# A change to a kernel

A Trainium2 kernel in Tile. Each change is traced through the code before it is run; then its result is given, and at the end why.

## The inputs

From the reference program:

~~~python
D_MODEL = 1024
BATCH = 1
SEQ = 256
DEPTH = 2
CHUNK = 64
N_META = 16
EPS = 1e-6
GLA_HEADS = 4
GLA_DV = D_MODEL // 2 // GLA_HEADS
GLA_DK = GLA_DV // 2
GLA_LOWRANK = 16
GLA_TAU = 16.0
FOX_DH = 64
FOX_HEADS = D_MODEL // 2 // FOX_DH
Q_BLOCK = 128
FORGET_BIAS_INIT = 4.0
D_FF = 128 * (-(-8 * D_MODEL // (3 * 128)))
CONV_W = 3
GLA_WIDTH = GLA_HEADS * GLA_DV
FOX_WIDTH = FOX_HEADS * FOX_DH
MIX_WIDTH = GLA_WIDTH + FOX_WIDTH
IN_SIZES = (GLA_HEADS * GLA_DK, GLA_HEADS * GLA_DK, GLA_WIDTH, GLA_WIDTH, GLA_LOWRANK,
            FOX_WIDTH, FOX_WIDTH, FOX_WIDTH, FOX_HEADS)
N_IN = sum(IN_SIZES)
DEPTH_2 = 1
ATTN_HEADS = 8
ATTN_KV_HEADS = 2
ATTN_HEAD_DIM = 64
Q_PER_KV = ATTN_HEADS // ATTN_KV_HEADS
WINDOW = 128
ATTN_BLOCK = WINDOW
ATTN_WIDTH = ATTN_HEADS * ATTN_HEAD_DIM
KV_WIDTH = ATTN_KV_HEADS * ATTN_HEAD_DIM
HGRN_HEADS = 4
HGRN_KEY_DIM = 128
HGRN_VAL_DIM = 128
HGRN_WIDTH = HGRN_HEADS * HGRN_VAL_DIM
HGRN_KEY_WIDTH = HGRN_HEADS * HGRN_KEY_DIM
def setup_inputs(seed=0):
    out = dict(first_inputs(seed))
    for name, value in second_inputs(seed + 1).items():
        if name != "x":
            out[name + "_2"] = value
    return out
def setup_inputs(seed=0):
    import zlib
    import numpy as np
    out = dict(_drawn_inputs(seed))
    spreads = {}
    factors = {'gla_norm': 2.797,
     'ln1_pre_2': 4.45,
     'ln1_post_2': 8.0,
     'ln2_post_2': 36.013,
     'attn_sinks_2': 21.648,
     'attn_out_norm_2': 5.398,
     'hgrn_lb_2': 8.0,
     'hgrn_out_norm_2': 8.0,
     'b_router_group_2': 3.673,
     'b_router_expert_2': 6.757}
    for name, (base, spread) in spreads.items():
        noise = np.random.default_rng([zlib.crc32(name.encode()), seed]).standard_normal(out[name].shape)
        drawn = base * np.exp(spread * noise) if base else spread * noise
        out[name] = __import__('jax').numpy.asarray(drawn.astype(out[name].dtype))
    for name, factor in factors.items():
        out[name] = (out[name] * factor).astype(out[name].dtype)
    return out
~~~

## The kernel

This version passes the check below. Parts that the changes do not touch are left out, as marked.

~~~python
from contextlib import ExitStack
import concourse.bass as bass
import concourse.tile as tile
from concourse import mybir
from concourse._compat import with_exitstack
F32 = mybir.dt.float32
F32R = mybir.dt.float32r
BF = mybir.dt.bfloat16
I32 = mybir.dt.int32
U32 = mybir.dt.uint32
AF = mybir.ActivationFunctionType
OP = mybir.AluOpType
AX = mybir.AxisListType
PSUM = bass.MemoryType.PSUM
NEG = -1e30
NT = 272
NM = 16
EPS = 1e-6
@with_exitstack
def kernel_body(ctx: ExitStack, tc: tile.TileContext, a: dict, out: bass.AP, dump=None):
    nc = tc.nc
    ctx.enter_context(tc.manual_schedule())
    pe, act, dve, pool, sp = nc.tensor, nc.scalar, nc.vector, nc.gpsimd, nc.sync
    def sb_pool(name, side="left", scope=ctx, **kw):
        return scope.enter_context(tc.tile_pool(name=name, bufs=1, side=side, **kw))
    const = sb_pool("const")
    state = sb_pool("state")
    small = sb_pool("small")
    ring = sb_pool("ring")
    ps_scope = ctx.enter_context(ExitStack())
    ps = ps_scope.enter_context(tc.tile_pool(name="ps", bufs=1, space=PSUM))
    split_scope = ctx.enter_context(ExitStack())
    xp = sb_pool("xp", "right", split_scope)
    split = sb_pool("split", "right", split_scope)
    slots_scope = ctx.enter_context(ExitStack())
    const1 = sb_pool("const1", "right", slots_scope)
    slots = sb_pool("slots", "right", slots_scope)
    def bank(tag, bufs, shape=(128, 512), dtype=F32):
        return ps.tile(list(shape), dtype, name=tag, tag=tag, bufs=bufs)
    def mm_bank(shape=(128, NT)):
        return bank("mm", 2, shape)
    def at_bank(shape=(128, 512)):
        return bank("at", 2, shape)
    def lg_bank(shape=(128, 512)):
        return bank("lg", 2, shape)
    def slot(tag, bufs, dtype=F32, n=NT, name=None):
        return slots.tile([128, n], dtype, name=name or tag, tag=tag, bufs=bufs)
    def sm(shape, name, bufs=2, dtype=F32):
        return small.tile(list(shape), dtype, name=name, tag=name, bufs=bufs)
    RING = 5
    def raw_tile(pl=ring, bufs=RING, tag="raw"):
        return pl.tile([128, 2048], F32, name="raw", tag=tag, bufs=bufs)
    ones = const1.tile([128, NT], BF)
    pool.memset(ones, 1.0)
    jp = const1.tile([128, 128], F32)
    pool.iota(jp, pattern=[[1, 128]], base=0, channel_multiplier=-1, allow_small_or_imprecise_dtypes=True)
    xmeta = raw_tile()[:16, :1024]
    xtok = raw_tile().rearrange("p (i d) -> p i d", i=2)
    def x_load(c):
        for i in range(2):
            cs = slice(c * 512, c * 512 + 512)
            sp.dma_start(xtok[:, i, cs], a["x"][0, i * 128:(i + 1) * 128, cs])
    x_load(0)
    act.dma_start(xmeta, a["meta_tokens"])
    where = {}
    groups = [["attn_norm", "b_alpha"], ["ffn_norm", "gla_norm", "fox_norm", "final_norm", "c_2", "b_ada_2"],
              ["ln1_pre_2", "ln1_post_2", "ln2_pre_2", "ln2_post_2", "attn_out_norm_2", "hgrn_lb_2",
               "hgrn_out_norm_2"]]
    vrow, vcol, nrow, vdma = [], [], [], [[], [], []]
    for g, names in enumerate(groups):
        r = slots.tile([128, NT], F32, name="vrow", tag="tmp", bufs=8)
        n = 0
        for name in names:
            v = a[name].rearrange("(k p) -> k p", p=128) if len(a[name].shape) == 1 else \
                a[name].rearrange("l (k p) -> (l k) p", p=128)
            m = v.shape[0]
            vdma[g].append((r[n:n + m, :128], v))
            where[name] = (g, n, m)
            n += m
        vrow.append(r), nrow.append(n)
        vcol.append(const.tile([128, n], F32, name="vcol%d" % g))
    for o, v in vdma[0]:
        act.dma_start(o, v)
    ready = const.tile([128, 1], F32)
    dve.memset(ready, 0.0)
    act.activation(ready, ready, AF.Copy)
    w_au = const1.tile([16, 2, 256], F32)
    act.dma_start(w_au, a["w_alpha_up"].rearrange("l r c -> r l c"))
    bfor = const.tile([128, 2], F32)
    dve.memset(bfor, 0.0)
    for g in (32, 64, 96):
        act.dma_start(bfor[g:g + 8, :], a["b_forget"].rearrange("l h -> h l"))
    W = {"q": [], "next": 0, "tiles": {}, "from": {}}
    def wsm_load(l, eng):
        wsm = slots.tile([128, 8, 128], F32, name="wsm", tag="wsm", bufs=1)
        (pool if l else dve).memset(wsm, 0.0)
        wl = a["w_in"][l].rearrange("(k p) m -> p k m", p=128)
        eng.dma_start(wsm[:, :, 0:16], wl[:, :, 1536:1552])
        eng.dma_start(wsm[:, :, 32:40], wl[:, :, 3088:3096])
        W["tiles"][l, "sm"] = wsm
    def wsm_copy(l):
        wsm = W["tiles"][l, "sm"]
        for g in (64, 96):
            dve.tensor_copy(wsm[:, :, g:g + 8], wsm[:, :, 32:40])
    ident = const.tile([128, 128], F32)
    dve.tensor_scalar(ident, jp, 0.0, None, op0=OP.is_equal)
    invd = const.tile([128, 1], F32)
    dve.memset(invd, 1.0 / 1024)
    nhalf = const.tile([128, 16], F32)
    dve.memset(nhalf, -0.5)
    def to_cols(g):
        pt = at_bank((128, 128))
        n = nrow[g]
        pe.transpose(pt[:, 0:n], vrow[g][:n, :128], ident[:n, :n])
        act.activation(vcol[g], pt[:, :n], AF.Copy)
    def cols(name):
        g, r0, n = where[name]
        return vcol[g][:, r0:r0 + n]
    def col(name, i):
        return cols(name)[:, i:i + 1]
    def stream_add(key, shape, ap):
        W["q"].append((key, shape, ap))
    def stream_load(pl):
        if W["next"] == len(W["q"]):
            return
        key, shape, ap = W["q"][W["next"]]
        if callable(ap):
            ap = ap()
        t = raw_tile(*pl)
        n = 1
        for s in shape:
            n *= s
        v = t[:, :n]
        if len(shape) == 2:
            v = v.rearrange("p (k m) -> p k m", k=shape[0])
        if W["next"] == 0:
            sp.dma_start(v[:, 0:4, 0:128], ap[:, 0:4, 0:128])
            x_load(1)
            sp.dma_start(v[:, 4:8, 0:128], ap[:, 4:8, 0:128])
            sp.dma_start(v[:, :, 128:256], ap[:, :, 128:256])
        else:
            step = 256 if W["next"] == len(W["q"]) - 1 else shape[-1]
            for c in range(0, shape[-1], step):
                sp.dma_start(v[..., c:c + step], ap[..., c:c + step])
        W["tiles"][key] = v
        W["from"][key] = pl
        W["next"] += 1
    def stream_done(key):
        del W["tiles"][key]
        stream_load(W["from"].pop(key))
    def add_cols(key, w, c0, n=256):
        stream_add(key, (w.shape[0] // 128, n), w[:, c0:c0 + n].rearrange("(k p) m -> p k m", p=128))
    P = {"seq": [], "next": 0, "out": {}, "half": [], "used": 0, "pool": 4, "cap": 1 << 30}
    LA, SPLITS = 3, 4
    def piece_add(key, half):
        P["seq"].append((key, half))
    def piece_high(limit):
        while P["next"] < min(len(P["seq"]), limit, P["cap"]):
# ... lines 159 to 174 left out
            wh = split.tile([128, 8, 128], F32R, name="wh", tag="wh", bufs=SPLITS)[:, :kk]
# ... lines 176 to 179 left out
    def piece_low():
        for i, key, half, kk, srcs, wh in P["half"]:
            wl = split.tile([128, 8, 128], F32R, name="wl", tag="wl", bufs=SPLITS)[:, :kk]
# ... lines 183 to 192 left out
    def piece_take(ahead=LA):
        i = P["used"]
        P["used"] += 1
        piece_high(i + ahead if ahead < LA else i + 1 + LA)
        piece_low()
        return P["out"].pop(i)
    def piece_mm(po, piece, x, ks, tsl, first, last, off=0, late=False):
        wh, wl = piece
        n = len(ks)
        for j, k in enumerate(ks):
            xh, xl = x[k]
            f, e = first and j == 0, last and j == n - 1
            pe.matmul(po, wh[:, k - off], xh[:, tsl], start=f, stop=False)
            pe.matmul(po, wh[:, k - off], xl[:, tsl], start=False, stop=False)
            if not late:
                pe.matmul(po, wl[:, k - off], xh[:, tsl], start=False, stop=e)
        for j, k in enumerate(ks if late else ()):
            pe.matmul(po, wl[:, k - off], x[k][0][:, tsl], start=False, stop=last and j == n - 1)
    IN_TILES = [("fv0", 2576), ("fv1", 2832), ("fq0", 1552), ("fk0", 2064), ("fq1", 1808), ("fk1", 2320),
                ("gk", 256), ("gv0", 512), ("gv1", 768), ("gq", 0), ("gr0", 1024), ("gr1", 1280)]
    w_ada = a["w_ada_2"][0]
    def add_ada(g, k):
        stream_add(("ada", g, k), (2048,), w_ada[k * 128:(k + 1) * 128, g * 2048:(g + 1) * 2048])
# ... lines 216 to 237 left out
            for g, (k0, kn) in enumerate(((0, 8), (8, 8), (16, 6))):
                if l == 1 and j * 3 + g < 8:
                    add_ada(2, j * 3 + g)
                add_cols((l, "d", j, g), a["w_down"][l][k0 * 128:(k0 + kn) * 128], j * 256)
                piece_add((l, "d", j, g), 0), piece_add((l, "d", j, g), 1)
    w_in2, w_out2 = a["w_in_2"][0], a["w_out_2"][0]
    for j in (5, 6, 2, 0, 1, 3, 4, 7, 8, 9, 10):
        add_cols((2, "i", j), w_in2, j * 256)
        if j == 1:
            for m in range(4):
                piece_add((2, "q", m), 0)
        elif j != 0:
            piece_add((2, "i", j), 0), piece_add((2, "i", j), 1)
    for j in range(4):
        stream_add((2, "o", j), (2, 1024), w_out2[j * 256:(j + 1) * 256].rearrange("(k p) m -> p k m", p=128))
        piece_add((2, "o", j), 0), piece_add((2, "o", j), 1)
    FIXED, WIDE = 8, 12
    GROUPS = [(x, x + 1) for x in range(0, FIXED, 2)]
    for n, x in enumerate(range(WIDE, 32, 4)):
        GROUPS.append(tuple(range(x, x + 4)))
        if FIXED + 2 * n < WIDE:
            GROUPS.append((FIXED + 2 * n, FIXED + 2 * n + 1))
    def expert_src(n, x):
        w = a["w_exp_%s_2" % n][0]
        if x < FIXED:
            return w[x].rearrange("(k p) m -> p k m", p=128)
        def src():
            e = nc.values_load(W["order"][0:1, x - FIXED:x - FIXED + 1], engines=[mybir.EngineType.SP], min_val=FIXED,
                               max_val=31)
            return w.rearrange("e (k p) m -> e p k m", p=128)[bass.ds(e, 1)].rearrange("e p k m -> (e p) k m")
        return src
    for group in GROUPS:
        for n in ("gate", "up", "down"):
            for x in group:
                stream_add((3, n, x), (8, 256) if n != "down" else (2, 1024), expert_src(n, x))
    R1 = (ring, RING)
    for i in range(RING - 2):
        stream_load(R1)
        if i == 0:
            wsm_load(0, sp)
        if i == 1:
            for o, v in vdma[1] + vdma[2]:
                sp.dma_start(o, v)
    hT = state.tile([128, 8, NT], F32)
    def xslot(tag):
        return xp.tile([128, NT], F32R, name=tag, tag=tag, bufs=8)
    def split_x(src, g, n=NT):
        xh, xl = xslot("xh"), xslot("xl")
        act.activation(xh[:, :n], src, AF.Copy, scale=g)
        dve.scalar_tensor_tensor(xl[:, :n], src, g, xh[:, :n].bitcast(F32), op0=OP.mult, op1=OP.subtract)
        return xh, xl
    def sq_acc(acc, src, first):
        if first:
            act.activation(acc, src, AF.Square)
        else:
            sq = slot("tmp", 8)[:, :acc.shape[1]]
            act.activation(sq, src, AF.Square)
            dve.tensor_tensor(acc, acc, sq, op=OP.add)
    def rms_cols(acc, n):
        offs = [0, 128, n - 128] if n > 256 else [0, 128]
        m = len(offs)
        pm = at_bank((128, m))
        for i, o in enumerate(offs):
            pe.matmul(pm[:, i:i + 1], acc[:, o:o + 128], invd, start=True, stop=True)
        xx, r3 = sm((128, 3), "xx"), sm((128, 3), "r3")
        dve.tensor_scalar(xx[:, :m], pm, EPS, None, op0=OP.add)
        pool.tensor_tensor(r3[:, :m], xx[:, :m], nhalf[:, :m], op=OP.pow)
        return r3, offs
    def spread(r3, offs, n, pl=None):
        pr = at_bank((128, n))
        for i, o in enumerate(offs):
            pe.transpose(pr[:, o:o + 128], r3[:, i:i + 1].to_broadcast([128, 128]), ident)
        rbc = (pl or slots).tile([128, NT], F32, name="rbc", tag="rbc", bufs=1 if pl else 2)
        act.activation(rbc[:, :n], pr, AF.Copy)
        return rbc
    warm = at_bank((128, NT))
    for _ in range(16):
        pe.matmul(warm, ones[:, 0:128], ones, start=True, stop=True)
    to_cols(0)
    acc = slot("acc", 2)
    ALL = slice(0, NT)
    xs = []
    pts = []
    def x_copy(k):
        if k % 2:
            act.activation(hT[:, k], pts[k], AF.Copy)
        else:
            dve.tensor_copy(hT[:, k], pts[k])
    key, half = P["seq"][0]
    v = W["tiles"][key][:, :, 0:128]
    wh = split.tile([128, 8, 128], F32R, name="wh", tag="wh", bufs=SPLITS)
    P["half"].append((0, key, half, 8, [(slice(0, 128), v)], wh))
    P["next"] = 1
    for k in range(8):
# ... lines 332 to 336 left out
        xh, xl = xslot("xh"), xslot("xl")
        g = col("attn_norm", k)
        act.activation(xh, pt, AF.Copy, scale=g)
        dve.scalar_tensor_tensor(xl, pt, g, xh.bitcast(F32), op0=OP.mult, op1=OP.subtract)
# ... lines 341 to 344 left out
        if k in (2, 3):
            x_copy(k - 2)
    piece_low()
    piece_high(2)
    for k in range(2, 8):
        x_copy(k)
    piece_low()
    wsm_copy(0)
    for _ in range(2):
        stream_load(R1)
    def squares():
        for g in range(2):
            sq = slots.tile([128, 4, NT], F32, name="sq", tag=("fvt", "gvt")[g], bufs=1)
            act.activation(sq, hT[:, 4 * g:4 * g + 4], AF.Square)
            ac = slot("tmp", 8) if g else acc
            dve.tensor_reduce(ac, sq.rearrange("p k t -> p t k"), axis=AX.X, op=OP.add)
        dve.tensor_tensor(acc, acc, ac, op=OP.add)
    identb = const.tile([128, 128], BF)
    before = const.tile([128, 128], BF)
    onesb = const.tile([128, 128], BF)
    cmask = const1.tile([128, 128], BF)
    eqs = const1.tile([128, 4, 8], F32)
    nsel = const1.tile([128, 8, 128], BF)
    reset = const1.tile([128, NT], BF)
    cb = const1.tile([128, NT], BF)
    ccol = const1.tile([128, 4, 88], F32)
    ccolf = ccol.rearrange("p a b -> p (a b)")
    hgla = const.tile([128, 8], F32)
    def conv_col(l, j, c):
        o = (l * 3 + j) * 44 + c
        return ccolf[:, o:o + 1]
    def conv_bias(l, c):
        o = 264 + l * 44 + c
        return ccolf[:, o:o + 1]
    modT = const.tile([128, 48], F32)
    gains = const.tile([128, 4, 8], F32)
    shp = const.tile([128, 8, 2, 2], F32R)
    lt = const.tile([128, 5, 4], F32)
    sink = const.tile([128, 2, 8], F32)
    hgain = const.tile([128, 4], F32)
    crep = const1.tile([128, 8, 32], F32)
    ada_ps = {}
    def late_setup():
        to_cols(1), to_cols(2)
        pool.memset(reset, 1.0)
        pool.memset(reset[:, 0:1], 0.0)
        pool.memset(reset[:, 16:272:64], 0.0)
        pool.memset(cb, 0.0)
        iq = eqs[:, 3]
        pool.iota(iq, pattern=[[1, 8]], base=0, channel_multiplier=-1, allow_small_or_imprecise_dtypes=True)
        yield
        dve.tensor_scalar(identb, jp, 0.0, None, op0=OP.is_equal)
        dve.tensor_scalar(before, jp, 0.0, None, op0=OP.is_gt)
        pool.memset(onesb, 1.0)
        dve.tensor_scalar(cmask, jp, 0.0, NEG, op0=OP.is_gt, op1=OP.mult)
        for i in range(3):
            dve.tensor_scalar(eqs[:, i], iq, -32.0 * (i + 1), -1.0, op0=OP.is_equal, op1=OP.mult)
        yield
        dve.tensor_tensor(eqs[:, 0], eqs[:, 0], eqs[:, 1], op=OP.add)
        dve.tensor_tensor(eqs[:, 0], eqs[:, 0], eqs[:, 2], op=OP.add)
        dve.tensor_copy(nsel, eqs[:, 0, :, None].to_broadcast([128, 8, 128]))
        yield
    def later_setup():
        crow = slots.tile([88, 4, 128], F32, name="crow", tag="gob", bufs=2)
        cw = a["conv_w"].rearrange("l j (c p) -> (l j c) p", p=128)
        for i in range(3):
            sp.dma_start(crow[:, i], cw[i * 88:(i + 1) * 88])
        sp.dma_start(sink[:, 0], a["attn_sinks_2"].to_broadcast([128, 8]))
        sp.dma_start(crow[:, 3], a["conv_b"].rearrange("l (c p) -> (l c) p", p=128))
        for _ in range(3):
            yield
        pt = at_bank((128, 4, 88))
        for i in range(4):
            pe.transpose(pt[:, i], crow[:, i], ident[:88, :88])
        act.activation(ccol, pt, AF.Copy)
        yield
        dve.tensor_scalar(hgla, cols("gla_norm"), 0.5, None, op0=OP.mult)
        lbr = cols("hgrn_lb_2")
        dve.tensor_tensor(lt[:, 0], lbr[:, 0:4], lbr[:, 4:8], op=OP.max)
        dve.tensor_tensor(lt[:, 1], lbr[:, 0:4], lt[:, 0], op=OP.subtract)
        dve.tensor_tensor(lt[:, 2], lbr[:, 4:8], lt[:, 0], op=OP.subtract)
        yield
        th = sm((128, 8), "silu_c")
        act.activation(th, cols("c_2"), AF.Exp, scale=-1.0)
        act.activation(lt[:, 1:3], lt[:, 1:3], AF.Exp)
        yield
        dve.tensor_scalar(th, th, 1.0, None, op0=OP.add)
        dve.reciprocal(th, th)
        dve.tensor_tensor(th, th, cols("c_2"), op=OP.mult)
        dve.tensor_copy(crep, th[:, :, None].to_broadcast([128, 8, 32]))
        yield
# ... lines 436 to 442 left out
    def ada_step(g, k):
        if k == 0:
            ada_ps[g] = bank("o0", 1)
        w = W["tiles"][("ada", g, k)]
        for b in range(4):
            pe.matmul(ada_ps[g][32 * b:32 * b + 32, :], crep[:, k], w[:, b * 512:(b + 1) * 512],
                      start=k == 0, stop=k == 7, skip_group_check=True)
        stream_done(("ada", g, k))
        if k == 7:
            ada_ps[g, "m"] = slots.tile([128, 512], F32, name="mods", tag="osq", bufs=1)
            act.activation(ada_ps[g, "m"], ada_ps[g], AF.Copy)
    def ada_end(g):
        m = ada_ps[g, "m"]
        pt = at_bank((128, 4, 128))
        for s_ in range(4):
            pe.transpose(pt[:, s_], m[:, s_ * 128:(s_ + 1) * 128], ident)
        dve.tensor_tensor(modT[:, g * 16:(g + 1) * 16].rearrange("p (b s) -> p s b", b=4), pt[:, :, 0:128:32],
                          cols("b_ada_2")[:, g * 16:(g + 1) * 16].rearrange("p (b s) -> p s b", b=4), op=OP.add)
    def mod(i):
        return modT[:, i * 8:(i + 1) * 8]
# ... lines 463 to 465 left out
    def at(d, fn, *args, first=False):
        q = later.setdefault(now[0] + d, [])
        q.insert(0 if first else len(q), (fn, args))
    def tick(fill=True):
        now[0] += 1
        if fill:
            piece_high(P["used"] + 1 + LA)
        for fn, args in later.pop(now[0], []):
            fn(*args)
        if fill:
            piece_low()
    def flush():
        while later:
            tick(False)
    def pump(n=1):
        for _ in range(n):
            for g in list(live):
                try:
                    next(g)
                except StopIteration:
                    live.remove(g)
    def token_major(tag, chunks, meta_bank=at_bank):
        vt = slots.tile([128, 2, 512], F32, name=tag, tag=tag, bufs=1)
        vm = slots.tile([16, 512], F32, name=tag + "m", tag=tag + "m", bufs=1)
# ... lines 490 to 503 left out
    for l in range(2):
# ... lines 505 to 507 left out
        def fox_v():
            while "B" not in qkv:
                yield
            qkv["fvt"] = token_major("fvt", qkv["fv"], lg_bank)
            yield
        def fox():
            fvt, fvm = qkv["fvt"]
            o_t = [bank("o%d" % i, 1, (128, 8, 64)) for i in range(2)]
            den = [slots.tile([128, 8], F32, name="den", tag="den%d" % i, bufs=1) for i in range(3)]
# ... lines 517 to 534 left out
            def turn(j, i):
                for p in range(2):
# ... lines 537 to 543 left out
                    pT = slots.tile([128, 384], F32, name="pT", tag="pT", bufs=3)
# ... lines 545 to 547 left out
            def pv(j, i):
                for p in range(2):
                    h = 2 * j + p
                    pT = st.pop((h, i))
                    hs = slice(h * 64, h * 64 + 64)
                    pe.matmul(o_t[i][:, h], pT[:16, 0:128], fvm[:, hs], start=True, stop=False)
                    for b in range(i + 1):
                        pe.matmul(o_t[i][:, h], pT[:, 128 + b * 128:256 + b * 128], fvt[:, b, hs],
                                  start=False, stop=b == i)
            def norm(i):
                n = 16 if i == 2 else 128
                o = o_t[i]
                sq = slots.tile([128, 512], F32, name="osq", tag="osq", bufs=1)
                act.activation(sq[:n], o.rearrange("p a b -> p (a b)"), AF.Square)
                f = slots.tile([128, 4, 8], F32, name="nf", tag="nf", bufs=2)
# ... lines 563 to 570 left out
            def norm2(i, n, o, f):
                obs[i] = slots.tile([128, 8, 64], F32, name="ob", tag="ob", bufs=3)
                dve.tensor_tensor(obs[i][:n], o, f[:n, 3, :, None].to_broadcast([n, 8, 64]), op=OP.mult)
            lgs = []
            o_t.append(None)
            def meta1():
# ... lines 577 to 584 left out
                e = slots.tile([16, 8, 16], F32, name="em", tag="em", bufs=1)
# ... lines 586 to 592 left out
            def meta2(e):
                pt = at_bank((16, 8, 16))
                for h in range(8):
                    pe.transpose(pt[:, h], e[:, h], ident[:16, :16])
                pm = slots.tile([16, 8, 16], F32, name="pm", tag="pm", bufs=1)
                act.activation(pm, pt, AF.Copy)
                return pm
            def meta3(pm):
                o_t[2] = lg_bank((16, 8, 64))
                for h in range(8):
                    pe.matmul(o_t[2][:, h], pm[:, h], fvm[:, h * 64:h * 64 + 64], start=True, stop=True)
            todo = [(j, i) for j in range(4) for i in (0, 1)]
            nf = {}
            def meta():
                em = meta1()
                yield
                yield
                pm = meta2(em)
                yield
                meta3(pm)
                nf[2] = norm(2)
                yield
                yield
                yield
                norm2(2, *nf[2])
            for s in range(len(todo) + 8):
# ... lines 619 to 634 left out
                if s >= len(todo) + 6:
                    while obs[2] is None:
                        yield
                    for c in (0, 1) if s == len(todo) + 6 else (2, 3):
# ... lines 639 to 643 left out
                        mh, ml = slot("big", 44, F32R), slot("big", 44, F32R)
                        g = col("fox_norm", l * 4 + c)
                        act.activation(mh, pt, AF.Copy, scale=g)
                        dve.scalar_tensor_tensor(ml, pt, g, mh.bitcast(F32), op0=OP.mult, op1=OP.subtract)
                        mix[4 + c] = (mh, ml)
                yield
        def gla_k():
            Bc = qkv["B"]
            dB = [slot("big", 44, name="dB") for _ in range(2)]
            dec = slots.tile([128, 2, 4], F32, name="dec", tag="dec", bufs=2)
# ... lines 654 to 667 left out
            kdm = slots.tile([16, 256], F32, name="kdm", tag="osqm", bufs=1)
# ... lines 669 to 680 left out
        def gla_s():
# ... lines 682 to 686 left out
            S = [slot("big", 44, name="S")[:, :256].rearrange("p (a b) -> p a b", a=2) for c in range(5)]
# ... lines 688 to 706 left out
        def gla_o():
# ... lines 708 to 711 left out
            for par in range(2):
# ... lines 713 to 722 left out
                sq = slots.tile([128, 512], F32, name="osq", tag="osq", bufs=1)
                sqm = slots.tile([16, 256], F32, name="osqm", tag="osqm", bufs=1)
                act.activation(sq, po.rearrange("p a b c -> p (a b c)"), AF.Square)
                act.activation(sqm, pm.rearrange("p a b -> p (a b)"), AF.Square)
                ob = slots.tile([128, 4, 128], F32, name="gob", tag="gob", bufs=2)
                obm = slots.tile([16, 2, 128], F32, name="gobm", tag="obm", bufs=2)
                dve.tensor_copy(ob, po.rearrange("p a b c -> p (a b) c"))
                act.copy(obm, pm)
                f = slots.tile([128, 2, 6], F32, name="gf", tag="gf", bufs=2)
# ... lines 732 to 743 left out
        def gla_out(c):
            ob, obm = qkv["gob"][c % 2]
            pt = at_bank((128, NT))
            pe.transpose(pt[:, 0:16], obm[:, c // 2], ident[:16, :16])
            for i in range(2):
                pe.transpose(pt[:, 16 + i * 128:144 + i * 128], ob[:, i * 2 + c // 2], ident)
            t = slot("tmp", 8)
            dve.scalar_tensor_tensor(t, pt, hgla[:, l * 4 + c:l * 4 + c + 1], qkv["gr"][c], op0=OP.mult, op1=OP.mult)
            mh, ml = slot("big", 44, F32R), slot("big", 44, F32R)
            act.activation(mh, t, AF.Copy)
            at(1, lambda: dve.tensor_tensor(ml, t, mh.bitcast(F32), op=OP.subtract))
            mix[c] = (mh, ml)
        pj = {}
        def narrow():
            ps_ = at_bank((128, NT))
            piece_mm(ps_, piece_take(), xs, range(8), ALL, True, True)
            return ps_
# ... lines 761 to 763 left out
        zz = slots.tile([128, 3, NT], F32, name="zz", tag="gvt", bufs=1)
        ez = slots.tile([128, 3, NT], F32, name="ez", tag="fvt", bufs=1)
        def log_gates():
            gates = slot("big", 44, name="gates")
            dve.tensor_tensor(gates, psm, pj["rbc"], op=OP.mult)
            yield
            act.activation(zz[:, 2], gates, AF.Identity, bias=bfor[:, l:l + 1])
            for p in range(2):
                pz = at_bank((128, NT))
                pe.matmul(pz, w_au[:, l, p * 128:(p + 1) * 128], gates[:16], start=True, stop=True)
                act.activation(zz[:, p], pz, AF.Identity, bias=col("b_alpha", l * 2 + p))
            act.activation(ez, zz, AF.Abs)
            yield
            act.activation(ez, ez, AF.Exp, scale=-1.0)
            yield
            act.activation(ez, ez, AF.Ln, bias=1.0)
            yield
            dve.scalar_tensor_tensor(zz, zz, 0.0, ez, op0=OP.min, op1=OP.subtract)
            yield
            cs = slot("big", 44, name="cs")
            dve.tensor_tensor_scan(cs, ones, zz[:, 2], 0.0, op0=OP.mult, op1=OP.add)
            Bc = [slot("big", 44, name="Bc") for _ in range(2)]
            for p in range(2):
                dve.tensor_tensor_scan(Bc[p], reset, zz[:, p], 0.0, op0=OP.mult, op1=OP.add)
            qkv["B"] = Bc
            yield
            p1 = slot("tmp", 8, BF, name="p1")
            dve.tensor_copy(p1, cs)
            dve.tensor_copy(cb[32:40], p1[32:40])
            dve.tensor_tensor(cs, cs, p1, op=OP.subtract)
            yield
            p2 = slot("tmp", 8, BF, name="p2")
            dve.tensor_copy(p2, cs)
            dve.tensor_copy(cb[64:72], p2[64:72])
            dve.tensor_tensor(cs, cs, p2, op=OP.subtract)
            dve.tensor_copy(cb[96:104], cs[96:104])
            qkv["cb"] = 1
            yield
        def gr_out(t):
            th = slot("tmp", 8, name="th")
            act.activation(th, t, AF.Tanh, scale=0.5)
            at(1, gr_out2, t, th)
        def gr_out2(t, th):
            dve.scalar_tensor_tensor(t, th, 1.0, t, op0=OP.add, op1=OP.mult)
            qkv["grn"] = qkv.get("grn", 0) + 1
        def gla_outs():
            for c in range(4):
                while "gob" not in qkv or qkv.get("grn", 0) <= c:
                    yield
                gla_out(c)
                yield
        def in_out(n, po, t):
            if n[1] == "q":
                dve.scalar_tensor_tensor(t, po, 0.125, pj["rbc"], op0=OP.mult, op1=OP.mult)
            else:
                dve.tensor_tensor(t, po, pj["rbc"], op=OP.mult)
            if n[:2] == "gr":
                gr_out(t)
        u = 0
        for n, _ in IN_TILES:
            for half in range(2):
                tick()
                po = mm_bank() if u > (0 if l else 1) else lg_bank((128, NT))
                piece = piece_take()
                if l == 0 and u == 0:
                    piece_mm(po, piece, xs, range(8), ALL, True, True, late=True)
                    squares()
                else:
                    piece_mm(po, piece, xs, range(4), ALL, True, False)
                    if u >= (9 if l else 4):
                        pump()
                    piece_mm(po, piece, xs, range(4, 8), ALL, False, True)
                    if l == 0 and u == 2:
                        r3, offs = rms_cols(acc, NT)
                if u == (0 if l else 2):
                    if l == 0:
                        psm = narrow()
                    pj["rbc"] = spread(r3, offs, NT)
                    live.append(log_gates())
                if l == 0 and u == 3:
                    live.append(late_setup())
                if l == 0 and u == 12:
                    live.append(later_setup())
                t = slot("big", 44, name="pj")
                at(1 if l else max(1, 3 - u), in_out, n, po, t, first=l or u > 2)
                qkv.setdefault(n[:2], []).append(t)
                pump()
                for m, g in (("fv1", fox_v), ("fk0", fox), ("gk", gla_k), ("gv1", gla_s), ("gq", gla_o)):
                    if (n, half) == (m, 1):
                        at(2, lambda g=g: live.append(g()))
                u += 1
        live.append(gla_outs())
        NN = NT - T0
        TT = slice(T0, NT)
        acc = slot("acc", 2)
        xn = [None] * 8
        def out_1(m, po):
            dve.tensor_tensor(hT[:, m, T0:], hT[:, m, T0:], po, op=OP.add)
            xh, xl = xslot("xh"), xslot("xl")
            g = col("ffn_norm", l * 8 + m)
            act.activation(xh[:, :NN], hT[:, m, T0:], AF.Copy, scale=g)
            sq = acc if m == 0 else slot("tmp", 8)
            act.activation(sq[:, :NN], hT[:, m, T0:], AF.Square)
            xn[m] = xh, xl
            at(1, out_2, m, xh, xl, g, sq)
        def out_2(m, xh, xl, g, sq):
            dve.scalar_tensor_tensor(xl[:, :NN], hT[:, m, T0:], g, xh[:, :NN].bitcast(F32), op0=OP.mult,
                                     op1=OP.subtract)
            if m:
                dve.tensor_tensor(acc[:, :NN], acc[:, :NN], sq[:, :NN], op=OP.add)
        pos = {}
        for j, half in ((0, 0), (1, 0), (0, 1), (1, 1), (2, 0), (2, 1), (3, 0), (3, 1)):
            tick()
            ks = (0, 1, 2, 3) if half else (4, 5, 6, 7)
            while any(mix[k] is None for k in ks):
                pump()
                tick()
            piece = [w.rearrange("p (a b) c -> p a (b c)", b=2) for w in piece_take()]
            for h in range(2):
                m = 2 * j + h
# ... lines 884 to 892 left out
        NO = NN - D0
# ... lines 894 to 896 left out
        def conv_1(po, c, st):
            if c < 22 and c % 2 == 0:
                n = "fvt" if (c // 2) % 2 else "gvt"
                st["cv"] = slots.tile([128, 4, NT], F32, name="cv", tag=n, bufs=1)
            hs = slot("tmp", 8, name="hs")
            dve.tensor_tensor(hs[:, :NN], po, fl["rbc"][:, :NN], op=OP.mult)
            t = st["cv"][:, (c // 22) * 2 + c % 2, :NO]
            act.activation(t, hs[:, D0:NN], AF.Identity, bias=conv_bias(l, c), scale=conv_col(l, 2, c))
            st[c] = t
            at(1, conv_2, hs, t, c, st)
        def conv_2(hs, t, c, st):
            for j in (1, 0):
                s = 2 - j
                if D0:
                    o, i = t, hs[:, D0 - s:NN - s]
                else:
                    o, i = t[:, s:], hs[:, 0:NO - s]
                dve.scalar_tensor_tensor(o, i, conv_col(l, j, c), o, op0=OP.mult, op1=OP.add)
            if c >= 22:
                at(1, conv_3, t, c, st)
        def conv_3(t, c, st):
            act.activation(t, t, AF.Silu)
            at(1, conv_4, t, c, st)
        def conv_4(g, c, st):
            u = st.pop(c - 22)
            dve.tensor_tensor(u, u, g, op=OP.mult)
            mh, ml = slot("big", 44, F32R), slot("big", 44, F32R)
            act.activation(mh[:, :NO], u, AF.Copy)
            hid.append((mh, ml))
            at(1, lambda: dve.tensor_tensor(ml[:, :NO], u, mh[:, :NO].bitcast(F32), op=OP.subtract))
# ... lines 927 to 953 left out
        else:
            acc2 = slot("acc", 2)
            dve.scalar_tensor_tensor(gains[:, 0], mod(1), 1.0, cols("ln1_pre_2"), op0=OP.add, op1=OP.mult)
            dve.tensor_tensor(gains[:, 0], gains[:, 0], cols("final_norm"), op=OP.mult)
            dve.tensor_copy(shp[:, :, 0], mod(0)[:, :, None].to_broadcast([128, 8, 2]))
            dve.tensor_tensor(shp[:, :, 1], mod(0)[:, :, None].to_broadcast([128, 8, 2]),
                              shp[:, :, 0].bitcast(F32), op=OP.subtract)
        def down_1(m, po):
            dve.tensor_tensor(hT[:, m, D1:], hT[:, m, D1:], po, op=OP.add)
            xh, xl = xslot("xh"), xslot("xl")
            if l == 0:
                g, n, src = col("attn_norm", 8 + m), NT, hT[:, m]
            else:
                g, n, src = gains[:, 0, m:m + 1], 256, hT[:, m, 16:]
# ... lines 968 to 973 left out
            if l == 1:
                sq.append(acc2 if m == 0 else slot("tmp", 8))
                act.activation(sq[1][:, :NO], src, AF.Square, scale=col("final_norm", m))
            at(1, down_2, m, xh, xl, g, n, src, sq)
        def down_2(m, xh, xl, g, n, src, sq):
            dve.scalar_tensor_tensor(xl[:, :n], src, g, xh[:, :n].bitcast(F32), op0=OP.mult, op1=OP.subtract)
            if m:
                for s_, ac in zip(sq, (acc, acc2)):
                    dve.tensor_tensor(ac[:, :NO], ac[:, :NO], s_[:, :NO], op=OP.add)
# ... lines 983 to 995 left out
    if dump is not None and dump.shape[0] == 8:
        for k in range(8):
            sp.dma_start(dump[k], hT[:, k, 16:])
        return
    A2, B2 = slice(0, 256), slice(256, 257)
# ... lines 1001 to 1018 left out
    SHARED = [(ring2, 1, "shared%d" % i) for i in range(8)]
# ... lines 1020 to 1022 left out
    def c1(tag, bufs, shape=(256,), dtype=F32):
        return t2.tile([128] + list(shape), dtype, name=tag, tag=tag, bufs=bufs)
    turns = {}
    def ct():
        i = turns["ct"] = turns.get("ct", -1) + 1
        return sh[6][:, i % 5 * 257:i % 5 * 257 + 257]
    def pj():
        i = turns["pj"] = turns.get("pj", -1) + 1
        return sh[6][:, 1536 + i % 2 * 256:1792 + i % 2 * 256]
    Q4 = {"f": 0, "hb": 1, "lf": 2, "eb": 3, "emb": 4, "ke0": 5, "ke1": 0, "q": 1, "S0": 2, "S1": 3, "S2": 4, "S3": 5}
    def q4(name):
        i = Q4[name]
        return sh[i // 2][:, i % 2 * 1024:i % 2 * 1024 + 1024].rearrange("p (a b) -> p a b", a=4)
# ... lines 1036 to 1038 left out
    it = keep.tile([128, 2, 64], F32, name="it")
# ... lines 1040 to 1046 left out
    def w2k(name):
        return c1("w2k", 4, (512,), F32)
    def setup2():
# ... lines 1050 to 1089 left out
        for q in range(2):
            for k in range(4 * q, 4 * q + 4):
                act.activation(hT[:, k, 16:], hT[:, k, 16:], AF.Copy, scale=col("final_norm", k))
            yield
            for i in range(2):
# ... lines 1095 to 1107 left out
    H = {}
    def gates():
        F = H["F"]
        B, LF, EB, EMB = [q4(n) for n in ("hb", "lf", "eb", "emb")]
# ... lines 1112 to 1161 left out
    def head(h):
# ... lines 1163 to 1176 left out
        S = q4("S%d" % h).rearrange("p a b -> p (a b)")[:, :896].rearrange("p (c b) -> p c b", c=7)
# ... lines 1178 to 1271 left out
        def pv(i, j):
            pT = st.pop((i, j))
            for g in range(2):
                for b in range(i + 1):
                    pe.matmul(po[i][:, 4 * g + j], pT[:, g, b], sv[:, b, 64 * g:64 * g + 64], start=b == 0, stop=b == i)
# ... lines 1277 to 1312 left out
    def swa_out(c):
        pt = at_bank((128, 256))
        for i in range(2):
            pe.transpose(pt[:, i * 128:(i + 1) * 128], H["on"][i][:, c * 128:(c + 1) * 128], ident)
        if c < 1:
            mh, ml = [c1("mx", 2, (256,), F32R) for _ in range(2)]
        else:
            mh, ml = xslot("xh"), xslot("xl")
        g = col("attn_out_norm_2", c)
        act.activation(mh[:, A2], pt, AF.Copy, scale=g)
        dve.scalar_tensor_tensor(ml[:, A2], pt, g, mh[:, A2].bitcast(F32), op0=OP.mult, op1=OP.subtract)
        mix2[c] = (mh, ml)
    rb = {}
    def silu2(th, t, dst, kind, h):
        dve.scalar_tensor_tensor(dst, th[:, A2], 1.0, t[:, A2], op0=OP.add, op1=OP.mult)
        if kind == "h":
            dve.scalar_tensor_tensor(dst, dst, 0.5, H["EB"][:, h], op0=OP.mult, op1=OP.mult)
        H[kind, h, "done"] = 1
        if (kind, h) == ("g", 3):
            stream_load(SHARED[6])
    def proj_out(kind, h, po):
# ... lines 1334 to 1339 left out
        if kind == "f":
            if "F" not in H:
                H["F"] = q4("f")
            F = H["F"][:, h]
# ... lines 1344 to 1373 left out
    def values(vT):
        pt = at_bank((128, 2, 128))
        for i in range(2):
            pe.transpose(pt[:, i], vT[:, i * 128:(i + 1) * 128], ident)
        H["sv"] = sh[7][:, 1536:1792].rearrange("p (a b) -> p a b", a=2)
        act.activation(H["sv"], pt, AF.Copy)
# ... lines 1380 to 1402 left out
    def out_mm(k, i, piece, ds=(0, 1)):
        wh, wl = [w.rearrange("p (d a) b -> p d (a b)", d=2) for w in piece]
        mh, ml = mix2[k]
        ti = slice(i * 128, (i + 1) * 128)
        for x, w in ((mh, wh), (mh, wl), (ml, wh)):
            for d in ds:
                pe.matmul(pm[i][d], x[:, ti], w[:, d], start=k == 0 and x is mh and w is wh,
                          stop=k == 7 and x is ml, skip_group_check=True)
# ... lines 1411 to 1431 left out
    lgt = keep.tile([128, 2, 64], F32, name="lgt")
# ... lines 1433 to 1439 left out
    def mean_sq(i, d, c, src):
        sq = c1("sq", 2, (512,)).rearrange("p (a b) -> p a b", a=4)
        act.activation(sq, src, AF.Square, accum_out=ss[:, i, c + d:c + d + 1])
    def post_r(i, c, first):
        if first:
            dve.tensor_scalar(ss[:, i, c:c + 1], ss[:, i, c:c + 1], 1024 * EPS, None, op0=OP.add)
            return
        dve.tensor_scalar(ss[:, i, c + 2:c + 3], ss[:, i, c:c + 1], ss[:, i, c + 1:c + 2], 1.0 / 1024, op0=OP.add,
                          op1=OP.mult)
        pool.tensor_tensor(ss[:, i, c + 3:c + 4], ss[:, i, c + 2:c + 3], nhalf[:, :1], op=OP.pow)
    def sq_1(i, d):
        mean_sq(i, d, 0, pm[i][d].rearrange("p (a b) -> p a b", a=4))
    def gain_1(i, d):
        tt[i, d] = w2k("tt")
        dve.tensor_tensor(tt[i, d], pm[i][d], arow[:, 4 * d:4 * d + 4].rearrange("p a b -> p (a b)"), op=OP.mult)
    def sum_2(i, d):
        xd = xv[:, i, 4 * d:4 * d + 4]
        dve.scalar_tensor_tensor(xd, tt[i, d].rearrange("p (a b) -> p a b", a=4), ss[:, i, 3:4], xd, op0=OP.mult,
                                 op1=OP.add)
    def sq_2(i, d):
        mean_sq(i, d, 4, xv[:, i, 4 * d:4 * d + 4])
    def post_3(i, d, eng):
        pt = at_bank((128, 4, 128))
        for c in range(4):
            pe.transpose(pt[:, c], xv[:, i, 4 * d + c], ident)
        o = x3T[:, 4 * d:4 * d + 4, i * 128:(i + 1) * 128]
        if eng is act:
            act.activation(o, pt, AF.Copy)
        else:
            dve.tensor_copy(o, pt)
    def post_4(i):
        for k in range(8):
            for h in range(2):
                t = i * 128 + h * 64
                pe.matmul(pl[i][64 * h:64 * h + 64], x3T[:, k, t:t + 64], wrg[:, k], start=k == 0, stop=k == 7,
                          skip_group_check=True)
# ... lines 1476 to 1495 left out
    def held(i, *ds):
        for n, piece in enumerate(pieces):
            out_mm(4 + n, i, piece, ds)
# ... lines 1499 to 1509 left out
    x3T = sb_pool("t2e", "left", t2l_scope).tile([128, 8, 256], F32, name="x3T")
# ... lines 1511 to 1525 left out
    def keep_warm(n, w):
        for _ in range(n):
            pe.matmul(w, before, onesb, start=True, stop=True)
# ... lines 1529 to 1539 left out
    if dump is not None and dump.shape[0] == 2:
        for i in range(2):
            sp.dma_start(dump[i].rearrange("p (k d) -> p k d", k=8), xv[:, i])
        return
    t2l_scope.close()
# ... lines 1545 to 1548 left out
    p3 = ctx.enter_context(tc.tile_pool(name="p3", bufs=1, space=PSUM))
    def c3(tag, bufs, shape, dtype=F32):
        return t3.tile([128] + list(shape), dtype, name=tag, tag=tag, bufs=bufs)
    def b3(tag, bufs, shape=(512,)):
        return p3.tile([128] + list(shape), F32, name=tag, tag=tag, bufs=bufs)
    PQ, PR, XG, PT, WS, YG = {}, {}, {}, {}, {}, {}
# ... lines 1555 to 1575 left out
    def gather(p, q, tag="g"):
        pg = b3(tag, 2 if tag == "dn" else 1, (4, 128))
        for c in range(4):
            for i in range(2):
                pe.matmul(pg[:, c], xv[:, i, 4 * q + c], PR[p][:, i], start=i == 0, stop=i == 1)
        for c in range(4):
            k = 4 * q + c
            g, bb = gains[:, 2, k:k + 1], mod(3)[:, k:k + 1]
            if c % 2:
                dve.tensor_scalar(XG[p][:, k], pg[:, c], g, bb, op0=OP.mult, op1=OP.add)
            else:
                act.activation(XG[p][:, k], pg[:, c], AF.Identity, bias=bb, scale=g)
# ... lines 1588 to 1622 left out
    def down_1(sg):
        pt = b3("dn", 2, (2, 128))
        for f in range(2):
            pe.transpose(pt[:, f], sg[:, f * 128:(f + 1) * 128], ident)
        hm = c3("hm", 1, (2, 128))
        dve.tensor_copy(hm, pt)
        return hm
# ... lines 1630 to 1633 left out
        def products(pd, group, c0, c1):
            for f in range(2):
                for s in group:
                    r = slice(m * s, m * s + m)
                    pe.matmul(pd[r], hm[:, f, r], W["tiles"][3, "down", GROUPS[p][s]][:, f, c0:c1], start=f == 0,
                              stop=f == 1, skip_group_check=True)
        def parts(pd, c0, c1):
            act.activation(yh[:, c0:c1], pd, AF.Copy, scale=WS[p])
            dve.scalar_tensor_tensor(yl[:, c0:c1], pd, WS[p], yh[:, c0:c1].bitcast(F32), op0=OP.mult, op1=OP.subtract)
# ... lines 1643 to 1663 left out
    LAST = len(GROUPS) - 1
    def scatter(p, some=range(4), q=None):
        for c in some:
            i, d = c // 2, c % 2
            if q is not None and d != q // 2:
                continue
            r = slice(0, 512) if q is None else slice(q % 2 * 256, q % 2 * 256 + 256)
            for n, part in enumerate(YG[p]):
                pe.matmul(y[i][d][:, r], PT[p][:, i * 128:(i + 1) * 128], part[:, d * 512 + r.start:d * 512 + r.stop],
                          start=p == 0 and n == 0, stop=p == LAST and n == 1, skip_group_check=True)
# ... lines 1674 to 1688 left out
    NV = 32 - FIXED
# ... lines 1690 to 1694 left out
    def ranks(step):
        sq_ = [128, NV, NV]
        cmp = t3.tile(sq_, F32, name="cmp", tag="yh" if step else "yl", bufs=1) if step < 2 else W["cmp"]
# ... lines 1698 to 1725 left out
    def over_both(o, hot, v):
        for j in range(2):
            dve.tensor_tensor(t4[:, j], hot[:, j], v[:, j, :, None].to_broadcast([128, 2, 32]), op=OP.mult)
        dve.tensor_tensor(o, t4[:, 0], t4[:, 1], op=OP.add)
    def two_parts(c, w):
        dve.tensor_copy(w2[:, :, c, 0], w[:, :, c])
        dve.tensor_tensor(w2[:, :, c, 1], w[:, :, c], w2[:, :, c, 0].bitcast(F32), op=OP.subtract)
# ... lines 1733 to 1755 left out
    def most_over(mx):
        pt = b3("g", 1, (128,))
        pe.transpose(pt[0:1, :], mx, ident)
        dve.tensor_reduce(over[0:1], pt[0:1, :], axis=AX.X, op=OP.max)
    def dense():
# ... lines 1761 to 1766 left out
        for i in range(2):
            h2T = t3.tile([128, 8, 128], F32, name="h2T", tag="xg%d" % (1 - LAST % 2), bufs=1)
            for k in range(8):
                z = t3.tile([128, 128], F32, name="z", tag="sg", bufs=1)
# ... lines 1771 to 1774 left out
            with tc.For_i(0, 32, 1) as e:
# ... lines 1776 to 1779 left out
                for n, c0 in (("gate", 0), ("up", 256)):
                    for f in range(2):
                        w = wf_[:, f].rearrange("p (a b) -> p a b", a=4)
                        src = a["w_exp_%s_2" % n][0].rearrange("e (k p) m -> e p k m", p=128)
                        src = src[bass.ds(e, 1), :, 4 * f:4 * f + 4, :]
                        sp.dma_start(w, src.rearrange("e p k m -> (e p) k m"))
                        for k in range(4):
                            pe.matmul(pg[:, c0:c0 + 256], h2T[:, 4 * f + k], w[:, k], start=f == 0 and k == 0,
                                      stop=f == 1 and k == 3, skip_group_check=True)
                wd = [wf_[:, f] for f in range(2)]
                for f in range(2):
                    src = a["w_exp_down_2"][0][bass.ds(e, 1), f * 128:(f + 1) * 128, :]
                    sp.dma_start(wd[f], src.rearrange("e p m -> (e p) m"))
                sg = c3("sg", 1, (256,))
                act.activation(sg, pg[:, 0:256], AF.Silu)
# ... lines 1795 to 1804 left out
    def last_sq(i, d):
        if "fin" not in W:
            W["fin"], W["res"] = [raw_tile(*R1).rearrange("p (d m) -> p d m", d=4) for _ in range(2)]
        act.activation(W["fin"][:, 2 * i + d], y[i][d], AF.Square, accum_out=ss[:, i, d:d + 1])
    def last_gain(i, d):
        tt[i, d] = W["res"][:, 2 * i + d].rearrange("p (a b) -> p a b", a=4)
        dve.tensor_tensor(tt[i, d], y[i][d].rearrange("p (a b) -> p a b", a=4), gbrow[:, 4 * d:4 * d + 4], op=OP.mult)
    def last_sum(i, d, eng):
        xd = xv[:, i, 4 * d:4 * d + 4]
        if eng is pool:
            act.activation(tt[i, d], tt[i, d], AF.Copy, scale=ss[:, i, 3:4])
            pool.tensor_tensor(tt[i, d], tt[i, d], xd, op=OP.add)
        else:
            dve.scalar_tensor_tensor(tt[i, d], tt[i, d], ss[:, i, 3:4], xd, op0=OP.mult, op1=OP.add)
        o = out[0, i * 128:(i + 1) * 128, d * 512:(d + 1) * 512].rearrange("p (a b) -> p a b", a=4)
        (act if d else sp).dma_start(o, tt[i, d])
    for p in range(len(GROUPS)):
        if p == LAST:
# ... lines 1823 to 1825 left out
            gbrow = t3.tile([128, 8, 128], F32, name="gbrow", tag="xg%d" % (1 - p % 2), bufs=1)
# ... lines 1827 to 1863 left out
_INS = ["x", "meta_tokens", "attn_norm", "w_in", "w_alpha_up", "b_alpha", "b_forget", "gla_norm", "fox_norm", "w_out",
        "ffn_norm", "w_up", "conv_w", "conv_b", "w_down", "final_norm", "c_2", "ln1_pre_2", "ln1_post_2", "ln2_pre_2",
        "ln2_post_2", "w_ada_2", "b_ada_2", "w_in_2", "attn_sinks_2", "attn_out_norm_2", "hgrn_lb_2",
        "hgrn_out_norm_2", "w_out_2", "w_router_group_2", "b_router_group_2", "w_router_expert_2",
        "b_router_expert_2", "w_exp_gate_2", "w_exp_up_2", "w_exp_down_2"]
def kernel(**inputs):
# ... lines 1870 to 1874 left out
    for name in _INS:
        v = np.ascontiguousarray(inputs[name])
        arrays[f"in_{name}_dram"] = v
        aps[name] = nc.dram_tensor(f"in_{name}_dram", v.shape, mybir.dt.from_np(v.dtype), kind="ExternalInput").ap()
    out = nc.dram_tensor("out_0_dram", (1, 256, 1024), F32, kind="ExternalOutput").ap()
# ... lines 1880 to 1884 left out
~~~

## The check

Each version is built for the chip and then run in the instruction-level simulator with its race detector on. The run must end, and the outputs must be finite and agree with the reference within bounds. A version can fail by a data race, a semaphore race, a deadlock, NaN or inf, wrong values, a read of memory that it has not written, or a refusal by the build. The simulator fills memory that was never written with NaN and refuses most reads of bytes that still belong to an earlier tile. Tile gives a tile its slot at its first write; tiles of one tag take their slots in the order in which the code first writes them, while other ready work may be reordered; a deadlock over slots is found when the kernel is built.

## Change 1, to the kernel above

~~~diff
--- before.py
+++ after.py
@@ -63,7 +63,7 @@
     x_load(0)
     act.dma_start(xmeta, a["meta_tokens"])
     where = {}
-    groups = [["attn_norm", "b_alpha"], ["ffn_norm", "gla_norm", "fox_norm", "final_norm", "c_2", "b_ada_2"],
+    groups = [["attn_norm"], ["b_alpha", "ffn_norm", "gla_norm", "fox_norm", "final_norm", "c_2", "b_ada_2"],
               ["ln1_pre_2", "ln1_post_2", "ln2_pre_2", "ln2_post_2", "attn_out_norm_2", "hgrn_lb_2",
                "hgrn_out_norm_2"]]
     vrow, vcol, nrow, vdma = [], [], [], [[], [], []]
@@ -85,11 +85,8 @@
     dve.memset(ready, 0.0)
     act.activation(ready, ready, AF.Copy)
     w_au = const1.tile([16, 2, 256], F32)
-    act.dma_start(w_au, a["w_alpha_up"].rearrange("l r c -> r l c"))
     bfor = const.tile([128, 2], F32)
     dve.memset(bfor, 0.0)
-    for g in (32, 64, 96):
-        act.dma_start(bfor[g:g + 8, :], a["b_forget"].rearrange("l h -> h l"))
     W = {"q": [], "next": 0, "tiles": {}, "from": {}}
     def wsm_load(l, eng):
         wsm = slots.tile([128, 8, 128], F32, name="wsm", tag="wsm", bufs=1)
@@ -278,6 +275,9 @@
         if i == 1:
             for o, v in vdma[1] + vdma[2]:
                 sp.dma_start(o, v)
+            sp.dma_start(w_au, a["w_alpha_up"].rearrange("l r c -> r l c"))
+            for g in (32, 64, 96):
+                sp.dma_start(bfor[g:g + 8, :], a["b_forget"].rearrange("l h -> h l"))
     hT = state.tile([128, 8, NT], F32)
     def xslot(tag):
         return xp.tile([128, NT], F32R, name=tag, tag=tag, bufs=8)
@@ -385,7 +385,7 @@
     crep = const1.tile([128, 8, 32], F32)
     ada_ps = {}
     def late_setup():
-        to_cols(1), to_cols(2)
+        to_cols(2)
         pool.memset(reset, 1.0)
         pool.memset(reset[:, 0:1], 0.0)
         pool.memset(reset[:, 16:272:64], 0.0)
@@ -837,6 +837,7 @@
                         r3, offs = rms_cols(acc, NT)
                 if u == (0 if l else 2):
                     if l == 0:
+                        to_cols(1)
                         psm = narrow()
                     pj["rbc"] = spread(r3, offs, NT)
                     live.append(log_gates())
~~~

### Trace

1. Hunks, in order.
 - Hunk 1: `b_alpha` moves from row group 0 to the head of group 1. This touches `vrow`, `vcol`, `nrow`, `where` and `vdma`.
 - Hunk 2: removes the ACT-queue loads of `w_au` and `bfor`; the tiles and `dve.memset(bfor, 0.0)` stay.
 - Hunk 3: issues those four loads on `sp`, at `i == 1`, after `vdma[1] + vdma[2]`.
 - Hunk 4: `late_setup` now does only `to_cols(2)`.
 - Hunk 5: `to_cols(1)` runs at l=0, u=2, before `narrow()`. It takes one "at" bank (2 bufs).

2. Shapes of the groups. `attn_norm` is indexed to 8+7, so group 0 has 16 rows (20 before). Group 1 was ffn 16, gla 8, fox 8, final 8, c 8 and b_ada 48, which is 96. With the 4 rows of `b_alpha` (2x256 over 128) it becomes 100. That fits the 128 partitions of `vrow`, the `(128, 128)` bank and `ident[:n, :n]`. The `vcol` columns total the same as before, so space does not grow meaningfully.

3. Are indices into group 1 stale after the 4-row shift? `where[name] = (g, n, m)` records the new offsets: `b_alpha` (1,0,4), `ffn_norm` (1,4,16), and so on to `b_ada_2` (1,52,48). Printed uses go through `cols` and `col`. For `b_alpha`, `col("b_alpha", l * 2 + p)` reaches columns 0..3 in the l, k order of the load. Rows 0..99, columns 0..127 are all written by the seven DMAs, so the transpose reads no unwritten byte.

4. Is vcol[1] written before its first read? `log_gates` is the earliest new reader.
 - At u=2 the code runs `to_cols(1)`, `narrow`, `spread`, then appends `log_gates`; the pump at the end of u=2 runs only the `gates` product.
 - At u=3, `late_setup` is appended behind it, and the pump at the end takes `log_gates` to `bias=col("b_alpha", ...)`. The ACT copy into vcol[1] was traced at u=2, so Tile sees a true dependence.
 - The other printed group 1 readers come later, among them `hgla` in `later_setup` (u=12) and `ffn_norm` in `out_1`. For l=1, `to_cols(1)` is not repeated, and vcol[1] lies in `const`, so it persists.

5. Are `w_au` and `bfor` still loaded before use? They are read in the same second step of `log_gates`. The new `sp` DMAs are traced in the `range(RING - 2)` loop, well before that. `bfor` has a DVE memset, then DMAs to rows 32:40, 64:72 and 96:104; the overlap with the memset is a tracked write-after-write. Queue order is not needed, since Tile inserts the waits. SP needs no PSUM access here, and `sp` issues plain HWDGE copies without cast.

6. Could SP stall in a cycle? Its queue holds stream load 0 with x, the `wsm` loads behind a DVE memset, stream load 1, the vectors, then the four new loads, then stream load 2. By data, the new `bfor` loads wait only on the early `bfor` memset, and the `w_au` load on no earlier instruction. The PE transpose of vrow[1] waits for those vectors, none of which waits on PE work at u=2. No cycle closes.

7. "at" banks by hand, calling the two slots A and B from `rms_cols` on: pm=A, group 1 pt=B, psm=A, pr=B. Before, psm held B and pr took A.
 - psm needs one of the two slots released, pm's or pt's: pm's only reader is the `xx` DVE op, already issued in `rms_cols` and independent of psm.
 - pr needs pt released: its reader is the ACT copy, issued ahead of the `rbc` copy on ACT.
 - pz0 needs `gates`: `dve.tensor_tensor(gates, psm, pj["rbc"])` precedes it by one generator step. It waits on rbc, which waits on pr in the other slot.
 - The `in_out` calls for u=0..2 run from the tick of u=3 (delays 3, 2, 1), so they still find `rbc`. They hold "lg" and "mm" banks, not "at".
 Does anything hold an "at" slot across this point? Lines of the k loop and `token_major` are partly left out. The printed `x_copy` reads of `pts` all precede u=0, and `fox_v` waits for "B", later than this stretch. No printed holder blocks.

8. Slots of "tmp" (8): vrow 0, 1, 2 take the first three writes in the same order as before. vrow[1] is now freed earlier, vrow[2] at the same place; this only relaxes pressure.

9. PE neighbours: a transpose between the `pm` matmuls and the narrow product. The three write separate live tiles, hence separate banks, so no `first_mm` clears another group's bits, since the Trainium skill's PSUM page confines the cleared region to one bank's quadrants.

10. Weighing: no fault follows from the printed lines. The riskiest new access is `col("b_alpha", ...)` at u=3, closed by `to_cols(1)` standing ahead of `narrow()` at u=2. The remaining doubt is a left-out line that indexes `vcol` directly or holds an "at" bank. The forecast is that the version passes.

Verdict before the run: it passes the check (chance of passing: 92 in 100).

### Result

The version passed the check.

## Why change 1 passed

A near version read memory that it had not written, or went out of bounds:

~~~text
RuntimeError: Attempt to read data for sbuf tensor vcol1_96 (id: 13) accessed memory that's uninitialized
~~~

From that version to this one:

~~~diff
--- before.py
+++ after.py
@@ -386,5 +386,5 @@
     ada_ps = {}
     def late_setup():
-        to_cols(1), to_cols(2)
+        to_cols(2)
         pool.memset(reset, 1.0)
         pool.memset(reset[:, 0:1], 0.0)
@@ -838,4 +838,5 @@
                 if u == (0 if l else 2):
                     if l == 0:
+                        to_cols(1)
                         psm = narrow()
                     pj["rbc"] = spread(r3, offs, NT)
~~~

The place where this could most easily have broken is the first read of `b_alpha`, which now lives in `vcol[1]`. At l=0, u=2 the code appends `log_gates()`, and the pump ending that trip runs it as far as the `gates` product. At u=3 `late_setup()` is appended behind it, so the closing pump runs `log_gates` first, and its second step reads `bias=col("b_alpha", l * 2 + p)`. The line that keeps this right is `to_cols(1)` ahead of `psm = narrow()` at u=2, whose ACT copy writes `vcol[1]` one trip earlier.

The near version still had `to_cols(1), to_cols(2)` at the head of `late_setup`, so the read was traced before any write of `vcol1`. Its message says so: `sbuf tensor vcol1_96` was read while "uninitialized". The read came first in program order, so no dependence could put a later write before it.

The rule comes from the code and the message: generators in `live` advance in append order, and a read must follow the write in traced order. The original kernel was safe because `b_alpha` sat in group 0, written by `to_cols(0)` before the loop.

On a chip. No chip run of this version is shown, and a pass in the simulator leaves that open.

The trace in hindsight. The forecast was right, and step 4 decided it: it put `log_gates` ahead of `late_setup` in the pump at u=3, and the write at u=2. The row counts of steps 2 and 3 recount correctly (16, 100, `b_ada_2` at 52).

Step 9 is false: "The three write separate live tiles, hence separate banks". By step 7's own order pm=A, pt=B, psm=A, so pm and psm use the same slot in turn. What separates them is pm's release after the `xx` read, which step 7 names.

Step 7 left open whether unseen lines hold an "at" slot, and step 10 whether any index `vcol` directly; the pass shows neither causes a failure in the check.

To carry over. When a vector moves to another packed group, find its earliest reader by stepping the generators in `live` in append order, and check that the group's unpacking call is traced before that read.
